# A change to a kernel

A Trainium2 kernel in raw Bass. Each change is traced through the code before it is run; then its result is given, and at the end why.

## The inputs

From the reference program:

~~~python
D_MODEL = 1024
BATCH = 1
SEQ = 256
DEPTH = 1
CHUNK = 64
N_META = 16
Q_BLOCK = 128
EPS = 1e-6
GLA_HEADS = 4
GLA_DK = 64
GLA_DV = 128
GLA_GATE_RANK = 16
GLA_TAU = 16.0
GLA_QK = GLA_HEADS * GLA_DK
GLA_VW = GLA_HEADS * GLA_DV
MLA_HEADS = 4
MLA_Q_RANK = 256
MLA_KV_RANK = 128
MLA_NOPE = 128
MLA_ROPE = 64
MLA_V = 128
MLA_OUT = MLA_HEADS * MLA_V
ROPE_BASE = 10000.0
D_MIX = GLA_VW + MLA_OUT
IN_WIDTHS = (GLA_QK, GLA_QK, GLA_VW, GLA_VW, GLA_GATE_RANK, MLA_Q_RANK, MLA_KV_RANK, MLA_ROPE)
D_IN = sum(IN_WIDTHS)
N_GROUPS = 8
EXPERTS_PER_GROUP = 8
N_EXPERTS = N_GROUPS * EXPERTS_PER_GROUP
TOP_K = 2
D_EXPERT = 512
MOE_BLOCK = 128
DEPTH_2 = 2
N_MEM = 256
N_MIXERS = 2
D_MIX_2 = D_MODEL
XA_HEADS = 4
XA_HEAD_DIM = D_MODEL // 16
D_XA = XA_HEADS * XA_HEAD_DIM
D_TOK = D_MIX_2 - D_XA
CONV_WIDTH = 3
ML_HEADS = 4
ML_HEAD_DIM = D_TOK // ML_HEADS
ML_CHUNK = 64
QK_CONV_WIDTH = 4
D_FF = 256 * int(math.ceil(8 * D_MODEL / 3 / 256))
LN_EPS = 1e-5
def setup_inputs(seed=0):
    out = dict(first_inputs(seed))
    for name, value in second_inputs(seed + 1).items():
        if name != "x":
            out[name + "_2"] = value
    return out
def setup_inputs(seed=0):
    import zlib
    import numpy as np
    out = dict(_drawn_inputs(seed))
    spreads = {}
    factors = {'gla_out_norm': 17.936,
     'mla_q_norm': 5.203,
     'mla_kv_norm': 6.314,
     'router_group_b': 33.719,
     'router_expert_b': 21.985,
     'head_norm_g_2': 29.938,
     'gla_b_a': 3.688,
     'ffn_norm': 7.242}
    for name, (base, spread) in spreads.items():
        noise = np.random.default_rng([zlib.crc32(name.encode()), seed]).standard_normal(out[name].shape)
        drawn = base * np.exp(spread * noise) if base else spread * noise
        out[name] = __import__('jax').numpy.asarray(drawn.astype(out[name].dtype))
    for name, factor in factors.items():
        out[name] = (out[name] * factor).astype(out[name].dtype)
    return out
~~~

## The kernel

This version passes the check below. Parts that the changes do not touch are left out, as marked.

~~~python
import numpy as np
from contextlib import ExitStack
import concourse.bass as bass
from concourse import mybir
F32 = mybir.dt.float32
I32 = mybir.dt.int32
ALU = mybir.AluOpType
ACT = mybir.ActivationFunctionType
AX = mybir.AxisListType
P = 128
D = 1024
KD = D // P
S = 256
TT = S // P
META = 16
L = S + META
# ... lines 17 to 21 left out
GH, DK, DV = 4, 64, 128
RANK, TAU = 16, 16.0
MH, NOPE, ROPE, MV = 4, 128, 64, 128
# ... lines 25 to 28 left out
NG, EG, NE, DE = 8, 8, 64, 512
# ... lines 30 to 37 left out
SLOTS = 8
XCHUNKS = 3 * NE
XH, XD = 4, 64
NM = 256
TOK = 768
HH, HD = 4, 192
FF = 2816
FC = 256
NFC = FF // FC
ALPHA = 4.0 ** 0.25
CW, QW = 3, 4
class Chain:
    def __init__(self, sem):
        self.sem, self.n = sem, 0
    def __call__(self, eng, ins):
# ... lines 53 to 58 stand in the diff
    def __getattr__(self, name):
        return self.tiles[name]
def mid(ap, n):
    return ap.unsqueeze(2).broadcast_to([ap.shape[0], ap.shape[1], n])
def rep(ap, n):
    return ap.unsqueeze(1).broadcast_to([ap.shape[0], n, ap.shape[1]])
# ... lines 65 to 82 left out
class Front:
    def __init__(self, K, M, E, Y):
        self.K, self.M, self.E, self.Y, self.nc, self.ps, self.dram = K, M, E, Y, K.nc, K.ps, K.dram
        sem = K.sem
        self.ld = {n: sem("f_ld_" + n) for n in ("x0", "x1", "small", "params", "a", "lat", "k", "q", "v", "r", "out", "mem", "kv")}
        self.made, self.shown, self.masked = sem("f_made"), sem("f_shown"), sem("f_masked")
        self.turned, self.proj, self.gla, self.mla, self.mem, self.route = (
            sem("f_" + n) for n in ("turned", "proj", "gla", "mla", "mem", "route"))
# ... lines 91 to 93 left out
    def sync(self, sp):
        K, M, Y, ld, dram = self.K, self.M, self.Y, self.ld, self.dram
# ... lines 96 to 114 left out
        for half in range(2):
            lo = half * ROPE
# ... lines 117 to 144 left out
    def tensor(self, pe):
        K, M, Y, ps, ld = self.K, self.M, self.Y, self.ps, self.ld
        uS = M.uT
        us = M.uT[:, :, META:L]
# ... lines 149 to 195 left out
        for hh in range(MH):
# ... lines 197 to 213 left out
        for hh in range(MH):
# ... lines 215 to 253 left out
        for n, (b, lo) in enumerate(((3, 0), (3, S), (0, 0), (0, S))):
# ... lines 255 to 264 left out
        def scores(qt, bank, n):
            for hh in range(MH):
                b, lo = bank(hh)
# ... lines 268 to 279 left out
        def half(n):
# ... lines 281 to 316 left out
        for hh in range(MH):
# ... lines 318 to 363 left out
        K, M, ps = self.K, self.M, self.ps
# ... lines 365 to 367 left out
        K, M, Y, ps, ld, dram = self.K, self.M, self.Y, self.ps, self.ld, self.dram
# ... lines 369 to 430 left out
        for half in range(2):
# ... lines 432 to 491 left out
        K, M, ps, ld = self.K, self.M, self.ps, self.ld
# ... lines 493 to 650 left out
        for n, mark in ((0, M.x1), (1, M.x2)):
            i = v.tensor_tensor(mark[:, :, :], mark[:, :, :], M.pos[:, :, :], ALU.mult)
        c(i)
        for n, mark in ((0, M.x1), (1, M.x2)):
# ... lines 655 to 659 left out
        K, M, ps = self.K, self.M, self.ps
# ... lines 661 to 666 left out
        K, M, ps = self.K, self.M, self.ps
# ... lines 668 to 671 left out
        K, M = self.K, self.M
# ... lines 673 to 689 left out
        K.pc(g, g.affine_select(out=K.earlier[:, :], in_=K.ones[:, :], compare_op=ALU.is_gt, fill=0.0, base=0, pattern=[[1, P]],
                                channel_multiplier=-1))
# ... lines 692 to 716 left out
class Experts:
    def __init__(self, K, E, N, X, front):
        sem = K.sem
        self.front = front
        self.K, self.E, self.N, self.X, self.nc, self.ps = K, E, N, X, K.nc, K.ps
        self.spent = sem("e_spent")
# ... lines 723 to 735 left out
    def sync(self, sp):
        K, E = self.K, self.E
        src = [K.dram["expert_w_" + kind][0].rearrange("e (p k) n -> e p (k n)", p=P) for kind in ("gate", "up", "down")]
        for c in range(SLOTS, XCHUNKS):
            if c == 3 * QUAD * OVER_AT:
                used = self.over(sp)
# ... lines 742 to 755 left out
    def tensor(self, pe):
        K, E, N, ps = self.K, self.E, self.N, self.ps
# ... lines 758 to 801 left out
        for q in range(QUADS):
# ... lines 803 to 830 left out
            if q == OVER_AT - 1:
                x = q % 2
                used = self.over(pe)
# ... lines 834 to 851 left out
    def scalar(self, a):
        K, E, N, ps, dram = self.K, self.E, self.N, self.ps, self.K.dram
# ... lines 854 to 864 left out
        for q in range(QUADS):
# ... lines 866 to 881 left out
            if q == OVER_AT - 1:
                x = q % 2
                used = self.over(a)
# ... lines 885 to 895 left out
    def vector(self, v):
        K, E, N, ps = self.K, self.E, self.N, self.ps
# ... lines 898 to 925 left out
        for q in range(QUADS):
# ... lines 927 to 937 left out
            if q == OVER_AT - 1:
                x = q % 2
                used = self.over(v)
                with v.Fori(0, OVER_QUADS) as o:
                    with v.If(used > o * QUAD):
# ... lines 943 to 952 left out
                        v.tensor_tensor(E.hid[:, :], E.act[:, :], ps[:, 1, :], ALU.mult).then_inc(self.o_hid, 1)
# ... lines 954 to 958 left out
                choose(q + 2)
RING = 8
FPOS = 3 * NFC
AT_CONV = FPOS
# ... lines 963 to 975 stand in the diff
    cs = {n: sem("c_" + n) for n in ("qx", "gate", "pad", "b", "xs_mm", "xmax", "xp", "xt_mm", "xt_out", "xo_mm", "xo_out",
                                     "xy_mm", "xy_out")}
    ls = {n: sem("l_" + n) for n in ("qx", "gates", "na", "lf", "em_in", "em", "row", "pad", "conv", "silu", "va", "og", "xs_mm",
                                     "xmax", "xp", "xt_mm", "xt_out", "xo_mm", "xo_out", "xy_mm", "xy_out", "bc_mm", "col_mm",
                                     "col", "wt", "masked", "sc_mm", "pt", "num_mm", "hv", "hroot", "ogg", "y", "y_mm", "y_out")}
    front = Front(K, M, E, Y)
    moe = Experts(K, E, N, X, front)
    W = X.ring
    wg = [dram["ffn_w_gate_2"][n // 2, n % 2].rearrange("(k p) n -> p k n", p=P) for n in range(4)]
    wu = [dram["ffn_w_up_2"][n // 2, n % 2].rearrange("(k p) n -> p k n", p=P) for n in range(4)]
    wd = [dram["ffn_w_down_2"][n // 2, n % 2].rearrange("(f p) n -> p f n", p=P) for n in range(4)]
# ... lines 987 to 992 left out
    E, QE = CW - 1, QW - 1
    SC = XD ** -0.5
    w8 = lambda i: W[:, i % RING, :].rearrange("p (k c) -> p k c", k=KD)
    w2 = lambda i: W[:, i % RING, :].rearrange("p (f c) -> p f c", f=2)
    yb = lambda t, m: ps[:, 4 + 2 * t + m, :]
# ... lines 998 to 1003 left out
    def wait_chunk(pe, i):
        pe.wait_ge(arrived[i % RING], 16 * (i // RING + 1))
    with nc.Block() as block:
        @block.sync
        def _(sp):
            def load(i, dst, src):
                if i >= RING:
                    sp.wait_ge(s["spent"], i - RING + 1)
                elif i == 0:
                    sp.wait_ge(moe.spent, XCHUNKS - QUAD)
                sp.dma_start(dst, src).then_inc(arrived[i % RING], 16)
# ... lines 1015 to 1025 stand in the diff
            front.sync(sp)
            moe.sync(sp)
            ffn(0)
            for n, c in enumerate(CONV):
                load(AT_CONV + n, w8(AT_CONV + n), wc[:, :, c * FC:(c + 1) * FC])
            out_weights(0, AT_CONV + 10)
            ffn(1)
            ffn(2)
            load(AT_LSTM, w8(AT_LSTM), wl[:, :, 4 * TOK + 2 * HH:4 * TOK + GQ])
            for n in range(12):
                load(AT_LSTM + 1 + n, w8(AT_LSTM + 1 + n), wl[:, :, n * FC:(n + 1) * FC])
            out_weights(1, AT_LSTM + 13)
            ffn(3)
            for t in range(TT):
                sp.wait_ge(s["rows"], 7 * TT - TT + t + 1)
                sp.dma_start(out[t * P:(t + 1) * P, :], h[:, t, :]).then_inc(s["stored"], 16)
# ... lines 1042 to 1112 stand in the diff
                    for k in range(KD):
                        mm = pe.matmul(ps[:, bank, f2 * S:(f2 + 1) * S], w8(i)[:, k, f2 * P:(f2 + 1) * P], N.xT[:, k, :],
                                       start=(k == 0), stop=(k == KD - 1))
                mm.then_inc(s["spent"], 1)
            def scores(a, layer):
                pe.wait_ge(a["qx"], 2)
                for n in range(TT * XH):
                    t, hh = divmod(n, XH)
                    mm = pe.matmul(ps[:, 4 + n // 2, (n % 2) * NM:(n % 2 + 1) * NM], X.qx[:, hh, t * P:(t + 1) * P],
                                   K.memk[:, layer, hh, :], start=True, stop=True)
                mm.then_inc(a["xs_mm"], 1)
# ... lines 1124 to 1130 left out
            def attend(a, layer):
                pe.wait_ge(a["xt_out"], 1)
                for n in range(TT * XH):
                    t, hh = divmod(n, XH)
                    for m in range(2):
                        mm = pe.matmul(ps[:, 4, n * XD:(n + 1) * XD], X.xpT[:, n, m, :], K.memv[:, layer, m, hh * XD:(hh + 1) * XD],
# ... lines 1137 to 1144 left out
            def out_project(at, tail):
                for t in range(TT):
                    for m in range(2):
                        for n, kk in enumerate(OUT_K):
# ... lines 1149 to 1151 left out
                            for k2 in range(2):
                                mm = pe.matmul(yb(t, m), X.mixT[:, 2 * kk + k2, t * P:(t + 1) * P],
# ... lines 1154 to 1188 left out
            def lstm():
# ... lines 1190 to 1211 left out
                for hh in range(HH):
                    mm = pe.matmul(ps[:, 6 + hh // 2, (hh % 2) * S:(hh % 2 + 1) * S], X.rowsel[:, hh, :], X.Mr[:, :],
# ... lines 1214 to 1220 left out
                def token_group(i, bank):
                    wait_chunk(pe, i)
                    for t in range(TT):
                        for k in range(KD):
                            mm = pe.matmul(ps[:, bank, t * FC:(t + 1) * FC], N.xT[:, k, t * P:(t + 1) * P], w8(i)[:, k, :],
# ... lines 1226 to 1235 left out
                PART = [(0, 1, 0), (2, 1, 64), (3, 4, 0), (5, 4, 64)]
# ... lines 1237 to 1239 left out
                for st in range(TT):
                    for hh in range(HH):
                        o = ps[:, 4 + hh // 2, (hh % 2) * S:(hh % 2 + 1) * S] if st == 0 else ps[:, 6, hh * P:(hh + 1) * P]
                        A, B, lo = PART[hh]
# ... lines 1244 to 1246 left out
                        mm = pe.matmul(o, kb[:, st * P:(st + 1) * P], qb[:, st * P:S], start=False, stop=True)
# ... lines 1248 to 1251 left out
                for t in range(TT):
                    for hh in range(HH):
                        o = ps[:, 4 + 2 * t + hh // 2, (hh % 2) * 256:(hh % 2) * 256 + HD + 1]
                        for st in range(t + 1):
                            mm = pe.matmul(o, X.wt[:, st, hh, t * P:(t + 1) * P], X.va[:, st, hh, :], start=(st == 0), stop=(st == t))
# ... lines 1257 to 1261 left out
                pe.wait_ge(ls["va"], 3)
                for t in range(TT):
                    pe.wait_ge(ls["y"], t + 1)
                    if t == 0:
                        pe.wait_ge(ls["og"], 3)
                    for m in range(6):
                        i = pe.transpose(ps[:, 2 * t + m // 4, (m % 4) * P:(m % 4 + 1) * P], X.hh[:, t, m * P:(m + 1) * P], K.ident[:, :])
                    i.then_inc(ls["y_mm"], 1)
                def tail(n):
                    if n == 1:
                        pe.wait_ge(ls["y_out"], TT)
# ... lines 1273 to 1289 stand in the diff
            def load_rows(j):
                a.wait_ge(s["rows"], TT * j)
                a.dma_start(N.b[:, :], rowb(j).partition_broadcast(P)).then_inc(moe.ld_rows, 16)
                a.dma_start(N.g[:, :], rowg(j).partition_broadcast(P)).then_inc(moe.ld_rows, 16)
            def norm(j):
# ... lines 1295 to 1301 stand in the diff
            def spread(j, t):
                a.wait_ge(s["turned"], 4 * j + 2 * t + 2)
                for k in range(4):
                    src = ps[:, 2 * t + 1, k * P:(k + 1) * P]
                    dst = N.xT[:, 4 + k, t * P:(t + 1) * P]
                    if j:
                        i = a.activation(dst, src, ACT.Identity, scale=gT(j, 4 + k), bias=bT(j, 4 + k))
                    else:
                        i = a.activation(dst, src, ACT.Copy, scale=gT(j, 4 + k))
                i.then_inc(s["xt_a"], 1)
            def warm_root():
# ... lines 1313 to 1333 stand in the diff
                a.wait_ge(q["xmax"], 1)
                for n in range(TT * XH):
                    a.activation(X.xp[:, n, :], ps[:, 4 + n // 2, (n % 2) * NM:(n % 2 + 1) * NM], ACT.Exp, bias=X.xmx[:, n:n + 1],
                                 scale=SC, accum_out=X.xsum[:, n:n + 1]).then_inc(q["xp"], 1)
            def p_out(q):
                a.wait_ge(q["xt_mm"], 1)
                a.activation(X.xpT[:, :, :, :].rearrange("p n m t -> p (n m t)"), ps[:, 4:8, :].rearrange("p b n -> p (b n)"),
                             ACT.Copy).then_inc(q["xt_out"], 1)
            def conv():
                def gate(g):
                    a.wait_ge(s["spent"], AT_CONV + 2 * g + 2)
# ... lines 1345 to 1384 left out
            for t in range(TT):
                a.wait_ge(moe.summed, TT * (QUADS - 1) + t + 1)
                K.ac(a, a.activation(N.junk[:, :], h[:, t, :], ACT.Square, accum_out=N.ss[:, t:t + 1]))
                a.activation(N.root[:, t:t + 1], N.ss[:, t:t + 1], ACT.Sqrt, bias=K.eps[:, 0:1], scale=1.0 / D).then_inc(s["sumsq"], 1)
# ... lines 1389 to 1392 left out
            ffn(1, 2)
            ffn(2, 3)
            lstm()
            ffn(3, 5)
        @block.vector
        def _(v):
            c = lambda i: K.vc(v, i)
# ... lines 1400 to 1406 stand in the diff
                    c(v.scalar_tensor_tensor(out=hm, in0=yb(t, m), scalar=scale, in1=hm, op0=ALU.mult, op1=ALU.add))
                    c(v.bn_stats(N.stats[:, t, m, :], hm))
                v.bn_aggr(N.mv[:, t, :], N.stats[:, t, :, :]).then_inc(s["mv"], 1)
            def scaled(j, t):
                v.wait_ge(s["root"], TT * (j - 1) + t + 1)
                c(v.reciprocal(N.root[:, t:t + 1], N.root[:, t:t + 1]))
                for m in range(2):
                    hm = h[:, t, m * 512:(m + 1) * 512]
                    v.tensor_scalar(hm, hm, N.mv[:, t, 0:1], N.root[:, t:t + 1], ALU.subtract, ALU.mult).then_inc(s["zn"], 1)
            def spread(j, t):
                v.wait_ge(s["turned"], 4 * j + 2 * t + 1)
                for k in range(4):
                    src = ps[:, 2 * t, k * P:(k + 1) * P]
                    dst = N.xT[:, k, t * P:(t + 1) * P]
                    if j:
                        i = v.tensor_scalar(dst, src, gT(j, k), bT(j, k), ALU.mult, ALU.add)
                    else:
                        i = v.tensor_scalar(dst, src, gT(j, k), None, ALU.mult)
                i.then_inc(s["xt_v"], 1)
            def rows(j):
                v.wait_ge(moe.ld_rows, 16 if j == 0 else 16 + 32 * j)
                for t in range(TT):
                    if j < 6:
                        v.wait_ge(s["turned"], 4 * j + 2 * t + 2)
                    else:
                        v.wait_ge(s["zn"], 4 * j + 2 * t + 2)
                    if j:
                        c(v.tensor_tensor(h[:, t, :], h[:, t, :], N.g[:, :], ALU.mult))
                        v.tensor_tensor(h[:, t, :], h[:, t, :], N.b[:, :], ALU.add).then_inc(s["rows"], 1)
                    else:
                        v.tensor_tensor(h[:, t, :], h[:, t, :], N.g[:, :], ALU.mult).then_inc(s["rows"], 1)
            def norm(j, scale, last):
# ... lines 1439 to 1461 stand in the diff
                v.tensor_copy(X.qx[:, 0::2, :], src[0:64, :, :]).then_inc(q["qx"], 1)
                v.tensor_copy(X.qx[:, 1::2, :], src[64:128, :, :]).then_inc(q["qx"], 1)
            def highest(q):
                v.wait_ge(q["xs_mm"], 1)
                c(v.tensor_reduce(X.xmx[:, :], ps[:, 4:8, :].rearrange("p b (n m) -> p (b n) m", n=2), AX.X, ALU.max))
                v.tensor_scalar(X.xmx[:, :], X.xmx[:, :], -SC, None, ALU.mult).then_inc(q["xmax"], 1)
            def attended(q):
                v.wait_ge(q["xp"], TT * XH)
                c(v.reciprocal(X.xsum[:, :], X.xsum[:, :]))
                v.wait_ge(q["xo_mm"], 1)
                v.tensor_tensor(X.xo[:, :, :].rearrange("p t (h e) -> p (t h) e", h=XH),
                                ps[:, 4, :].rearrange("p (n e) -> p n e", e=XD), mid(X.xsum[:, :], XD), ALU.mult).then_inc(q["xo_out"], 1)
            def turned_out(q):
                v.wait_ge(q["xy_mm"], 1)
# ... lines 1476 to 1481 stand in the diff
                    v.wait_ge(s["spent"], at + 2 * g + 3)
                    v.tensor_tensor(X.pad[:, 2 * g:2 * g + 2, E:E + S], X.cg[:, 2 * g:2 * g + 2, :],
                                    ps[:, (2 + 2 * g) % 4, :].rearrange("p (j t) -> p j t", j=2), ALU.mult).then_inc(cs["pad"], 1)
                    v.wait_ge(cs["pad"], g + 1)
                    for m in (2 * g, 2 * g + 1):
                        c(v.tensor_scalar(X.cv[:, m, :], X.pad[:, m, E:E + S], cw(m, E), None, ALU.mult))
                        for q in range(E):
                            c(v.scalar_tensor_tensor(out=X.cv[:, m, :], in0=X.pad[:, m, q:q + S], scalar=cw(m, q),
                                                     in1=X.cv[:, m, :], op0=ALU.mult, op1=ALU.add))
                def gated(g):
                    v.wait_ge(s["spent"], at + 8 + g)
# ... lines 1493 to 1496 left out
                product(1)
                product(2)
                attended(cs)
                gated(0)
                turned_out(cs)
                gated(1)
                gated(2)
# ... lines 1504 to 1510 stand in the diff
                c(v.tensor_scalar(X.fx[:, :], ps[0:HH, 0, S:2 * S], X.bg[:, 1:2], None, ALU.add))
                v.scalar_tensor_tensor(out=X.fe[:, :], in0=X.fx[:, :], scalar=-1.0, in1=X.fx[:, :], op0=ALU.mult,
                                       op1=ALU.min).then_inc(ls["na"], 1)
                def padded(g):
                    v.wait_ge(s["spent"], at + 2 + g)
                    v.tensor_copy(X.pad[:, 2 * g:2 * g + 2, QE:QE + S], ps[:, (2 + g) % 4, :].rearrange("p (j t) -> p j t", j=2))\
                     .then_inc(ls["pad"], 1)
                    v.wait_ge(ls["pad"], g + 1)
# ... lines 1519 to 1526 left out
                def values(n):
                    v.wait_ge(s["spent"], at + 8 + n)
                    for t in range(TT):
                        lo = n * FC
# ... lines 1531 to 1552 left out
                v.tensor_copy(X.col[:, :], ps[:, 5, 0:16]).then_inc(ls["col"], 1)
# ... lines 1554 to 1569 left out
                den = X.den[:, :, 0]
# ... lines 1571 to 1594 left out
                norm(5, 1.0 / ALPHA, at + 17)
            front.vector(v)
            moe.vector(v)
            for t in range(TT):
                v.wait_ge(s["sumsq"], t + 1)
                c(v.reciprocal(N.root[:, t:t + 1], N.root[:, t:t + 1]))
                for m in range(2):
                    hm = h[:, t, m * 512:(m + 1) * 512]
# ... lines 1603 to 1619 stand in the diff
            g.wait_ge(ls["wt"], TT * HH)
            g.affine_select(out=X.wt[:, 0, :, 0:P], in_=X.wt[:, 0, :, 0:P], compare_op=ALU.is_ge, fill=0.0, base=0,
                            pattern=[[0, HH], [1, P]], channel_multiplier=-1).then_inc(ls["masked"], 1)
            g.affine_select(out=X.wt[:, 1, :, P:S], in_=X.wt[:, 1, :, P:S], compare_op=ALU.is_ge, fill=0.0, base=0,
                            pattern=[[0, HH], [1, P]], channel_multiplier=-1).then_inc(ls["masked"], 1)
            g.wait_ge(ls["og"], 3)
            for t in range(TT):
                i = g.tensor_tensor(X.og[:, t, :], X.og[:, t, :], X.hg[:, :], ALU.mult)
            i.then_inc(ls["ogg"], 1)
def place(nc, into, prefix, at, end, **shapes):
    for name, (shape, dt) in shapes.items():
        into.tiles[name] = nc.alloc_sbuf_tensor_at(prefix + name, list(shape), dt, offset=at)
        at += -(-int(np.prod(shape[1:])) * 4 // 32) * 32
        assert at <= end, (name, at - end)
    return at
def f(*shape):
    return (shape, F32)
def network(nc, dram, out):
    K = Kit()
    K.nc, K.dram = nc, dram
    with ExitStack() as ctx:
        K.sem = lambda name: ctx.enter_context(nc.semaphore(name))
        K.vc, K.ac, K.pc = Chain(K.sem("v_chain")), Chain(K.sem("a_chain")), Chain(K.sem("p_chain"))
        K.ps = ctx.enter_context(nc.psum_tensor("banks", [P, 8, 512], F32))
        base = -(-nc.sbuf_base // 32) * 32
        size = (nc.sbuf_usable_end - base) // 128 * 128
        ctx.enter_context(nc.sbuf_tensor("arena", [P, size // 4], F32))
        end = base + size
# ... lines 1648 to 1650 left out
        at = place(nc, K, "c_", c1, end, memv=f(P, 2, TT, XH * XD))
        N, E, M, X, Y = Kit(), Kit(), Kit(), Kit(), Kit()
        at = place(nc, N, "n_", at, end, lnT=f(P, 170), stats=f(P, TT, 2, 6), mv=f(P, TT, 2), root=f(P, TT), ss=f(P, TT), warm=f(P, 1))
        at = place(nc, K, "k_", at, end, gate=f(P, 2, TT), slot=f(P, 2, TT), slotq=f(P, QUADS, 2 * TT),
                   table=((1, OVER_QUADS * QUAD + 1), I32))
        work = place(nc, E, "e_", at, end, fng=f(P, KD))
        A = end - SLOTS * 16384
        T = [A + n * 16384 for n in range(SLOTS)]
# ... lines 1659 to 1681 left out
        w2 = place(nc, M, "w_", w1, A, vM=f(P, GH * DV), kem=f(P, 2, 4, 2 * META))
# ... lines 1683 to 1701 left out
              e32=f(P, NE), off=f(P, NE))
        n1 = place(nc, N, "n_", low, A, lnr=f(104, P), cqr=f(66, P))
        n1 = place(nc, E, "e_", n1, A, one=f(P, 4, TT, P), pick=f(P, TT, P), mix=f(P, TT, P), mixT=f(P, 2, TT, P), act=f(P, DE),
                   xT=f(P, 2, KD, P), hid=f(P, DE), hT=f(P, 4, P), y=f(P, D))
# ... lines 1706 to 1717 stand in the diff
        whole(K, M, E, N, X, Y, out)
_INS = ['x', 'meta_tokens', 'mix_norm', 'w_in', 'gla_w_a2', 'gla_b_a', 'gla_out_norm', 'mla_q_norm', 'mla_w_qb',
        'mla_kv_norm', 'mla_w_kvb', 'w_out', 'ffn_norm', 'router_group_w', 'router_group_b', 'router_expert_w',
        'router_expert_b', 'expert_w_gate', 'expert_w_up', 'expert_w_down', 'final_norm', 'mem_2', 'ln_g_2', 'ln_b_2',
# ... lines 1722 to 1729 left out
def kernel(**inputs):
# ... lines 1731 to 1735 left out
    dram = {name: nc.dram_tensor("in_" + name, a.shape, mybir.dt.from_np(a.dtype), kind="ExternalInput").ap()
# ... lines 1737 to 1741 left out
~~~

## The check

Each version is built for the chip and then run in the instruction-level simulator with its race detector on. The run must end, and the outputs must be finite and agree with the reference within bounds. A version can fail by a data race, a semaphore race, a deadlock, NaN or inf, wrong values, a read of memory that it has not written, or a refusal by the build. The simulator fills memory that was never written with NaN and refuses most reads of bytes that still belong to an earlier tile.

## Change 1, to the kernel above

~~~diff
--- before.py
+++ after.py
@@ -53,6 +53,10 @@
         self.n += 1
         ins.then_inc(self.sem, 1)
         eng.wait_ge(self.sem, self.n)
+    def mark(self, ins):
+        self.n += 1
+        ins.then_inc(self.sem, 1)
+        return self.n
 class Kit:
     def __init__(self):
         self.tiles = {}
@@ -963,13 +967,21 @@
 AT_FFN = [0, FPOS + 14, 2 * FPOS + 14, 3 * FPOS + 31]
 AT_LSTM = 3 * FPOS + 14
 CHUNKS = 4 * FPOS + 31
-def gate_at(c):
-    return 2 * c if c < 2 else 5 + 3 * (c - 2)
-def down_at(c):
-    return 4 + 3 * c if c < NFC - 1 else FPOS - 1
+SUMS = 4
+SUM_AT = [0, 36, 69, 104]
+BANK_AT = [0, 0, 6, 9, 15, 21, 24]
+GU = {1: (0, 0), 2: (1, 0), 4: (1, 256), 6: (2, 0), 7: (2, 256), 5: (3, 0), 3: (3, 256)}
+DB = {1: 0, 2: 1, 6: 2, 5: 3, 3: 4, 7: 5, 4: 6}
+def sum_slot(n, x):
+    return (SUM_AT[n] + x) % SUMS
+def sum_before(n, x):
+    order = [(m, y) for m in range(4) for y in range(FPOS)]
+    for m, y in reversed(order[:order.index((n, x))]):
+        if sum_slot(m, y) == sum_slot(n, x):
+            return m, y
 def whole(K, M, E, N, X, Y, out):
     nc, ps, sem, dram, h = K.nc, K.ps, K.sem, K.dram, K.h
-    names = ("spent", "half", "act", "hid", "bank", "mv", "root", "zn", "turned", "xt_v", "xt_a", "rows", "sumsq", "stored",
+    names = ("spent", "used", "sum", "post", "hsum", "tx", "lone", "kept", "act", "hid", "bank", "mv", "root", "zn", "turned", "xt_v", "xt_a", "rows", "sumsq", "stored",
              "ld_lstm")
     s = {n: sem("s_" + n) for n in names}
     arrived = [sem(f"s_arrived{n}") for n in range(RING)]
@@ -1015,11 +1027,11 @@
             def ffn(n):
                 at = AT_FFN[n]
                 for c in range(NFC):
-                    load(at + gate_at(c), w8(at + gate_at(c)), wg[n][:, :, c * FC:(c + 1) * FC])
-                    load(at + gate_at(c) + 1, w8(at + gate_at(c) + 1), wu[n][:, :, c * FC:(c + 1) * FC])
-                    if c:
-                        load(at + down_at(c - 1), w2(at + down_at(c - 1)), wd[n][:, 2 * c - 2:2 * c, :])
-                load(at + FPOS - 1, w2(at + FPOS - 1), wd[n][:, 2 * NFC - 2:2 * NFC, :])
+                    load(at + 2 * c, w8(at + 2 * c), wg[n][:, :, c * FC:(c + 1) * FC])
+                    load(at + 2 * c + 1, w8(at + 2 * c + 1), wu[n][:, :, c * FC:(c + 1) * FC])
+                for c in range(NFC):
+                    i = at + 2 * NFC + c
+                    load(i, w2(i), wd[n][:, 2 * c:2 * c + 2, :])
             def out_weights(l, at):
                 for n, kk in enumerate(OUT_K):
                     load(at + n, w2(at + n), wo[l][:, 2 * kk:2 * kk + 2, :])
@@ -1042,71 +1054,94 @@
             sp.wait_ge(s["stored"], 16 * TT)
         @block.tensor
         def _(pe):
-            def turn(j):
-                for t in range(TT):
-                    for b in range(2):
-                        pe.wait_ge(s["zn"], 4 * j + 2 * t + b + 1)
-                        for k in range(4):
-                            i = pe.transpose(ps[:, 2 * t + b, k * P:(k + 1) * P], h[:, t, (4 * b + k) * P:(4 * b + k + 1) * P],
-                                             K.ident[:, :])
-                        i.then_inc(s["turned"], 1)
+            def turn(j, t):
+                for b in range(2):
+                    pe.wait_ge(s["zn"], 4 * j + 2 * t + b + 1)
+                    for k in range(4):
+                        i = pe.transpose(ps[:, 2 * t + b, k * P:(k + 1) * P], h[:, t, (4 * b + k) * P:(4 * b + k + 1) * P],
+                                         K.ident[:, :])
+                    i.then_inc(s["turned"], 1)
             def wait_x(j, k):
                 if k == 0:
                     pe.wait_ge(s["xt_v"], TT * (j + 1))
                 if k == 4:
                     pe.wait_ge(s["xt_a"], TT * (j + 1))
             def ffn(n, j):
-                at = AT_FFN[n]
-                def gate_up(c):
-                    b = c % 2
+                at, t0, t1 = AT_FFN[n], slice(0, P), slice(P, S)
+                def product(c, p):
+                    bank, lo = GU[p]
+                    bank += 4 if c % 2 == 0 else 0
+                    for which in range(2):
+                        i = at + 2 * c + which
+                        w, m = w8(i), N.sums[:, sum_slot(n, 2 * c + which), :, :].rearrange("p j (k f) -> p j k f", k=4)
+                        for k in range(4):
+                            a, b = {1: (w[:, k, 0:P], N.xT[:, k, t0]), 2: (w[:, 4 + k, 0:P], N.xT[:, 4 + k, t0]),
+                                    3: (m[:, 3, k, :], N.xT[:, 4 + k, t1]), 4: (w[:, 4 + k, P:FC], N.xs[:, 3, k, :]),
+                                    5: (m[:, 0, k, :], N.xs[:, 0, k, :]), 6: (m[:, 1, k, :], N.xs[:, 1, k, :]),
+                                    7: (m[:, 2, k, :], N.xs[:, 2, k, :])}[p]
+                            mm = pe.matmul(ps[:, bank, lo + which * P:lo + (which + 1) * P], a, b, start=(k == 0), stop=(k == 3))
+                        if p == 1 and which:
+                            mm.then_inc(s["lone"], 1)
+                        if p == 6:
+                            mm.then_inc(s["used"], 1)
+                        if p == 4:
+                            mm.then_inc(s["spent"], 1)
+                def plain(c):
+                    wait_chunk(pe, at + 2 * c)
+                    wait_chunk(pe, at + 2 * c + 1)
                     if c >= 2:
-                        pe.wait_ge(s["hid"], 2 * NFC * n + 2 * c - 2)
-                    for f2 in range(2):
-                        for which in range(2):
-                            i = at + gate_at(c) + which
-                            if f2 == 0:
-                                wait_chunk(pe, i)
-                            for k in range(KD):
-                                if c == 0 and f2 == 0 and which == 0:
-                                    wait_x(j, k)
-                                mm = pe.matmul(ps[:, 2 * b + f2, which * S:(which + 1) * S], w8(i)[:, k, f2 * P:(f2 + 1) * P],
-                                               N.xT[:, k, :], start=(k == 0), stop=(k == KD - 1))
-                            if f2:
-                                mm.then_inc(s["spent"], 1)
-                        if f2 == 0:
-                            mm.then_inc(s["half"], 1)
-                def down(c):
-                    i = at + down_at(c)
-                    wait_chunk(pe, i)
-                    pe.wait_ge(s["hid"], 2 * NFC * n + 2 * c + 2)
-                    for f2 in range(2):
-                        for t in range(TT):
-                            for m in range(2):
-                                mm = pe.matmul(yb(t, m), N.hT[:, c % 2, f2, t * P:(t + 1) * P], w2(i)[:, f2, m * 512:(m + 1) * 512],
-                                               start=(c == 0 and f2 == 0), stop=False)
-                    mm.then_inc(s["spent"], 1)
-                gate_up(0)
-                gate_up(1)
-                down(0)
+                        pe.wait_ge(s["post"], NFC * n + c - 1)
+                    product(c, 1)
+                    product(c, 2)
+                def mixed(c):
+                    pe.wait_ge(s["sum"], FPOS * n + 2 * c + 2)
+                    for p in (3, 5, 7, 6, 4):
+                        product(c, p)
+                def down(c, p):
+                    i, q = at + 2 * NFC + c, c % 4
+                    w, m = w2(i), N.sums[:, sum_slot(n, 2 * NFC + c), :, :]
+                    a, b = {1: (N.hT[:, c, 0, :], w[:, 0, 0:512]), 2: (N.hT[:, c, 2, :], w[:, 1, 0:512]),
+                            3: (N.hs[:, q, 3, :], w[:, 1, 512:D]), 4: (N.hT[:, c, 3, :], m[:, 3, :]),
+                            5: (N.hs[:, q, 0, :], m[:, 0, :]), 6: (N.hs[:, q, 1, :], m[:, 1, :]), 7: (N.hs[:, q, 2, :], m[:, 2, :])}[p]
+                    mm = pe.matmul(ps[:, DB[p], :], a, b, start=(c == 0), stop=(c == NFC - 1))
+                    if p == 4:
+                        mm.then_inc(s["spent"], 1)
+                    elif c == NFC - 1:
+                        mm.then_inc(s["bank"], 1)
+                def wait_down(c):
+                    wait_chunk(pe, at + 2 * NFC + c)
+                    pe.wait_ge(s["sum"], FPOS * n + 2 * NFC + c + 1)
+                    pe.wait_ge(s["hsum"], NFC * n + c + 1)
+                turn(j, 0)
+                pe.wait_ge(s["xt_v"], TT * j + 1)
+                pe.wait_ge(s["xt_a"], TT * j + 1)
+                plain(0)
+                turn(j, 1)
+                plain(1)
+                pe.wait_ge(s["tx"], n + 1)
+                mixed(0)
+                mixed(1)
                 for c in range(2, NFC):
-                    gate_up(c)
-                    if c < NFC - 1:
-                        down(c - 1)
-                for c in (NFC - 2, NFC - 1):
-                    wait_chunk(pe, at + down_at(c))
-                for t in range(TT):
-                    for m in range(2):
-                        for c in (NFC - 2, NFC - 1):
-                            if t == 0 and m == 0:
-                                pe.wait_ge(s["hid"], 2 * NFC * n + 2 * c + 2)
-                            for f2 in range(2):
-                                mm = pe.matmul(yb(t, m), N.hT[:, c % 2, f2, t * P:(t + 1) * P],
-                                               w2(at + down_at(c))[:, f2, m * 512:(m + 1) * 512],
-                                               start=False, stop=(c == NFC - 1 and f2 == 1))
-                            if t == 1 and m == 1:
-                                mm.then_inc(s["spent"], 1)
-                        if 2 * t + m < 3:
-                            mm.then_inc(s["bank"], 1)
+                    plain(c)
+                    mixed(c)
+                pe.wait_ge(s["post"], NFC * n + NFC - 1)
+                for c in range(2):
+                    wait_down(c)
+                    for p in (1, 2, 6, 5):
+                        down(c, p)
+                pe.wait_ge(s["post"], NFC * n + NFC)
+                for c in range(2):
+                    for p in (3, 7, 4):
+                        down(c, p)
+                for c in range(2, NFC - 2):
+                    wait_down(c)
+                    for p in (1, 2, 6, 5, 3, 7, 4):
+                        down(c, p)
+                wait_down(NFC - 2)
+                wait_down(NFC - 1)
+                for p in (1, 2, 6, 5, 3, 7, 4):
+                    down(NFC - 2, p)
+                    down(NFC - 1, p)
             def group(i, bank):
                 wait_chunk(pe, i)
                 for f2 in range(2):
@@ -1273,17 +1308,15 @@
                 out_project(at + 13, tail)
             front.tensor(pe)
             moe.tensor(pe)
-            turn(0)
             ffn(0, 0)
-            turn(1)
+            for t in range(TT):
+                turn(1, t)
             conv()
-            turn(2)
             ffn(1, 2)
-            turn(3)
             ffn(2, 3)
-            turn(4)
+            for t in range(TT):
+                turn(4, t)
             lstm()
-            turn(5)
             ffn(3, 5)
         @block.scalar
         def _(a):
@@ -1295,7 +1328,7 @@
                 for t in range(TT):
                     a.wait_ge(s["mv"], TT * (j - 1) + t + 1)
                     a.activation(N.root[:, t:t + 1], N.mv[:, t, 1:2], ACT.Sqrt, bias=K.eps[:, 3:4]).then_inc(s["root"], 1)
-                    if t == 1 and j < 6:
+                    if t == 0 and j < 6:
                         spread(j, 0)
                 if j < 6:
                     spread(j, 1)
@@ -1313,21 +1346,27 @@
                 a.activation(N.warm[:, :], K.eps[:, 3:4], ACT.Sqrt)
             def ffn(n, j, first=False):
                 at = AT_FFN[n]
-                load_rows(j + 1)
                 if first:
                     a.dma_start(X.bg[:, :], dram["b_gates_2"][0].rearrange("(j h) -> h j", h=HH), allow_slow_non_contiguous=True).then_inc(s["ld_lstm"], 16)
                     a.dma_start(X.hg[:, :], dram["head_norm_g_2"][0].rearrange("h d -> (h d)").partition_broadcast(P)).then_inc(s["ld_lstm"], 16)
                     a.dma_start(X.wgate[:, :, :], wl[:, :, 4 * TOK:4 * TOK + 2 * HH]).then_inc(ls["gates"], 16)
+                def keep(c):
+                    base = 4 if c % 2 == 0 else 0
+                    a.wait_ge(s["lone"], NFC * n + c + 1)
+                    a.activation(N.p1[:, c % 2, :, :], ps[:, base, 0:FC].rearrange("p (w t) -> p w t", w=2), ACT.Copy).then_inc(s["kept"], 1)
+                keep(0)
+                keep(1)
                 for c in range(NFC):
-                    b = c % 2
-                    for f2 in range(2):
-                        if f2 == 0:
-                            a.wait_ge(s["half"], NFC * n + c + 1)
-                        else:
-                            a.wait_ge(s["spent"], at + gate_at(c) + 2)
-                        if c >= 2:
-                            a.wait_ge(s["hid"], 2 * NFC * n + 2 * (c - 2) + f2 + 1)
-                        a.activation(N.act[:, b, f2, :], ps[:, 2 * b + f2, 0:S], ACT.Silu).then_inc(s["act"], 1)
+                    a.wait_ge(s["post"], NFC * n + c + 1)
+                    if c >= 2:
+                        a.wait_ge(s["hid"], NFC * n + c - 1)
+                    a.activation(N.act[:, c % 2, :, :], N.cb[:, c % 2, :, 0, :], ACT.Silu).then_inc(s["act"], 1)
+                    if c < NFC - 2:
+                        keep(c + 2)
+                    if c == 2:
+                        load_rows(j + 1)
+                a.wait_ge(s["bank"], BANK_AT[j + 1] + 1)
+                a.activation(N.pd[:, :], ps[:, DB[1], :], ACT.Copy).then_inc(s["kept"], 1)
                 warm_root()
                 norm(j + 1)
             def exps(q):
@@ -1400,7 +1439,7 @@
             def sums(j, t, scale, last):
                 for m in range(2):
                     if 2 * t + m < 3:
-                        v.wait_ge(s["bank"], 3 * (j - 1) + 2 * t + m + 1)
+                        v.wait_ge(s["bank"], BANK_AT[j] + 2 * t + m + 1)
                     else:
                         v.wait_ge(s["spent"], last)
                     hm = h[:, t, m * 512:(m + 1) * 512]
@@ -1439,23 +1478,155 @@
                 sums(j, 0, scale, last)
                 scaled(j, 0)
                 sums(j, 1, scale, last)
+                spread(j, 0)
+                scaled(j, 1)
+                spread(j, 1)
+            def merged(n, j, scale, last):
+                add = lambda t, m, x: K.vc.mark(v.scalar_tensor_tensor(out=h[:, t, m * 512:(m + 1) * 512], in0=x, scalar=scale,
+                                                                       in1=h[:, t, m * 512:(m + 1) * 512], op0=ALU.mult, op1=ALU.add))
+                after = lambda n: v.wait_ge(K.vc.sem, n)
+                got = lambda n: v.wait_ge(s["bank"], BANK_AT[j] + n)
+                prod = lambda p: ps[:, DB[p], :]
+                stats = lambda t, m: v.bn_stats(N.stats[:, t, m, :], h[:, t, m * 512:(m + 1) * 512])
+                both = lambda o, x, y: K.vc.mark(v.tensor_tensor(N.ud[:, o, :], x, y, ALU.add))
+                got(1)
+                x = add(0, 0, prod(1))
+                got(3)
+                v.wait_ge(s["kept"], (NFC + 1) * (n + 1))
+                u2 = both(0, N.pd[:, :], prod(6))
+                after(x)
+                x = add(0, 0, prod(2))
+                got(4)
+                after(u2)
+                u4 = both(1, N.ud[:, 0, :], prod(5))
+                after(x)
+                stats(0, 0)
+                after(u4)
+                x = add(0, 1, N.ud[:, 1, :])
+                got(5)
+                after(x)
+                c(add_last(0, 1, prod(3), scale))
+                c(stats(0, 1))
+                v.bn_aggr(N.mv[:, 0, :], N.stats[:, 0, :, :]).then_inc(s["mv"], 1)
+                got(6)
+                u3 = both(2, N.ud[:, 0, :], prod(7))
+                after(u3)
+                x = add(1, 1, N.ud[:, 2, :])
+                y = add(1, 0, N.ud[:, 2, :])
+                scaled(j, 0)
+                after(x)
+                x = add(1, 1, prod(5))
                 if j < 6:
                     spread(j, 0)
+                after(x)
+                stats(1, 1)
+                v.wait_ge(s["spent"], last)
+                after(y)
+                c(add_last(1, 0, prod(4), scale))
+                c(stats(1, 0))
+                v.bn_aggr(N.mv[:, 1, :], N.stats[:, 1, :, :]).then_inc(s["mv"], 1)
                 scaled(j, 1)
                 if j < 6:
                     spread(j, 1)
-                rows(j)
-            def ffn(n, j):
+            def add_last(t, m, x, scale):
+                hm = h[:, t, m * 512:(m + 1) * 512]
+                return v.scalar_tensor_tensor(out=hm, in0=x, scalar=scale, in1=hm, op0=ALU.mult, op1=ALU.add)
+            def weight_sums(n, x):
+                i, before = AT_FFN[n] + x, sum_before(n, x)
+                if before:
+                    m, y = before
+                    if y < 2 * NFC:
+                        v.wait_ge(s["used"], 2 * NFC * m + y + 1)
+                    else:
+                        v.wait_ge(s["spent"], AT_FFN[m] + y + 1)
+                wait_chunk(v, i)
+                o = N.sums[:, sum_slot(n, x), :, :]
+                if x < 2 * NFC:
+                    o, w = o.rearrange("p j (k f) -> p j k f", k=4), w8(i)
+                    a11, a12, a21, a22 = w[:, 0:4, 0:P], w[:, 4:8, 0:P], w[:, 0:4, P:FC], w[:, 4:8, P:FC]
+                    first = K.vc.mark(v.tensor_tensor(o[:, 0], a21, a22, ALU.add))
+                    v.tensor_tensor(o[:, 2], a11, a21, ALU.subtract)
+                    v.wait_ge(K.vc.sem, first)
+                    c(v.tensor_tensor(o[:, 1], o[:, 0], a11, ALU.subtract))
+                    v.tensor_tensor(o[:, 3], a12, o[:, 1], ALU.subtract).then_inc(s["sum"], 1)
+                else:
+                    w = w2(i)
+                    b11, b12, b21, b22 = w[:, 0, 0:512], w[:, 0, 512:D], w[:, 1, 0:512], w[:, 1, 512:D]
+                    first = K.vc.mark(v.tensor_tensor(o[:, 0], b12, b11, ALU.subtract))
+                    v.tensor_tensor(o[:, 2], b22, b12, ALU.subtract)
+                    v.wait_ge(K.vc.sem, first)
+                    c(v.tensor_tensor(o[:, 1], b22, o[:, 0], ALU.subtract))
+                    v.tensor_tensor(o[:, 3], b21, o[:, 1], ALU.subtract).then_inc(s["sum"], 1)
+            def token_sums(n, j):
+                v.wait_ge(s["xt_v"], TT * (j + 1))
+                v.wait_ge(s["xt_a"], TT * (j + 1))
+                b11, b12, b21, b22 = N.xT[:, 0:4, 0:P], N.xT[:, 0:4, P:S], N.xT[:, 4:8, 0:P], N.xT[:, 4:8, P:S]
+                first = K.vc.mark(v.tensor_tensor(N.xs[:, 0], b12, b11, ALU.subtract))
+                v.tensor_tensor(N.xs[:, 2], b22, b12, ALU.subtract)
+                v.wait_ge(K.vc.sem, first)
+                c(v.tensor_tensor(N.xs[:, 1], b22, N.xs[:, 0], ALU.subtract))
+                v.tensor_tensor(N.xs[:, 3], b21, N.xs[:, 1], ALU.subtract).then_inc(s["tx"], 1)
+            def ffn(n, j, again=False):
                 at = AT_FFN[n]
+                def post(cc):
+                    v.wait_ge(s["spent"], at + 2 * cc + 2)
+                    if n or cc:
+                        v.wait_ge(s["post"], NFC * n + cc)
+                    if cc >= 2:
+                        v.wait_ge(s["act"], NFC * n + cc - 1)
+                        v.wait_ge(s["hid"], NFC * n + cc - 1)
+                    base = 4 if cc % 2 == 0 else 0
+                    prod = lambda p: ps[:, base + GU[p][0], GU[p][1]:GU[p][1] + 256].rearrange("p (w t) -> p w t", w=2)
+                    u = lambda i: N.us[:, i, :, :]
+                    o = lambda f2, t: N.cb[:, cc % 2, 2 * f2 + t, :, :]
+                    v.wait_ge(s["kept"], (NFC + 1) * n + cc + 1)
+                    one = N.p1[:, cc % 2, :, :]
+                    u2 = K.vc.mark(v.tensor_tensor(u(0), one, prod(6), ALU.add))
+                    v.tensor_tensor(o(0, 0), one, prod(2), ALU.add)
+                    v.wait_ge(K.vc.sem, u2)
+                    u3 = K.vc.mark(v.tensor_tensor(u(1), u(0), prod(7), ALU.add))
+                    u4 = K.vc.mark(v.tensor_tensor(u(2), u(0), prod(5), ALU.add))
+                    v.wait_ge(K.vc.sem, u3)
+                    v.tensor_tensor(o(1, 1), u(1), prod(5), ALU.add)
+                    v.wait_ge(K.vc.sem, u4)
+                    v.tensor_tensor(o(0, 1), u(2), prod(3), ALU.add)
+                    v.tensor_tensor(o(1, 0), u(1), prod(4), ALU.add).then_inc(s["post"], 1)
+                def hidden(cc):
+                    v.wait_ge(s["act"], NFC * n + cc + 1)
+                    v.tensor_tensor(N.hT[:, cc, :, :], N.act[:, cc % 2, :, :], N.cb[:, cc % 2, :, 1, :], ALU.mult).then_inc(s["hid"], 1)
+                def hidden_sums(cc):
+                    v.wait_ge(s["hid"], NFC * n + cc + 1)
+                    if cc >= 4:
+                        v.wait_ge(s["spent"], at + 2 * NFC + cc - 3)
+                    o, x = N.hs[:, cc % 4], N.hT[:, cc]
+                    first = K.vc.mark(v.tensor_tensor(o[:, 0], x[:, 1], x[:, 3], ALU.add))
+                    v.tensor_tensor(o[:, 2], x[:, 0], x[:, 1], ALU.subtract)
+                    v.wait_ge(K.vc.sem, first)
+                    c(v.tensor_tensor(o[:, 1], o[:, 0], x[:, 0], ALU.subtract))
+                    v.tensor_tensor(o[:, 3], x[:, 2], o[:, 1], ALU.subtract).then_inc(s["hsum"], 1)
+                token_sums(n, j)
+                if not again:
+                    weight_sums(n, 0)
+                    weight_sums(n, 1)
+                weight_sums(n, 2)
+                weight_sums(n, 3)
                 for cc in range(NFC):
-                    b = cc % 2
-                    for f2 in range(2):
-                        v.wait_ge(s["act"], 2 * NFC * n + 2 * cc + f2 + 1)
-                        if cc >= 2:
-                            v.wait_ge(s["spent"], at + down_at(cc - 2) + 1)
-                        v.tensor_tensor(N.hT[:, b, f2, :], N.act[:, b, f2, :], ps[:, 2 * b + f2, S:2 * S],
-                                        ALU.mult).then_inc(s["hid"], 1)
-                norm(j + 1, 0.5 / ALPHA, at + FPOS)
+                    post(cc)
+                    weight_sums(n, 2 * cc + 4)
+                    weight_sums(n, 2 * cc + 5)
+                    hidden(cc)
+                    if cc == 0:
+                        rows(j)
+                    if cc >= NFC - 2:
+                        for m in range(2):
+                            hidden_sums(2 * (cc - NFC + 2) + m)
+                for cc in range(4, NFC):
+                    weight_sums(n, 2 * NFC + cc)
+                    hidden_sums(cc)
+                if n == 1:
+                    weight_sums(2, 0)
+                    weight_sums(2, 1)
+                merged(n, j + 1, 0.5 / ALPHA, at + FPOS)
             def queries(q, bank, at):
                 v.wait_ge(s["spent"], at + 1)
                 src = ps[:, bank, :].rearrange("p (j t) -> p j t", j=2)
@@ -1476,6 +1647,8 @@
                 v.tensor_copy(X.mixT[:, 6:8, :], ps[:, 5, :].rearrange("p (m t) -> p m t", m=2)).then_inc(q["xy_out"], 1)
             def conv():
                 at = AT_CONV
+                rows(1)
+                c(v.memset(X.pad[:, :, 0:QE], 0.0))
                 queries(cs, 0, at)
                 def product(g):
                     v.wait_ge(cs["gate"], g + 1)
@@ -1504,7 +1677,11 @@
                 norm(2, 1.0 / ALPHA, at + 14)
             def lstm():
                 at = AT_LSTM
+                rows(4)
                 queries(ls, 1, at)
+                v.memset(X.va[:, :, :, HD:HD + 1], 1.0)
+                for hh in range(HH):
+                    v.tensor_copy(X.rowsel[:, hh, :], K.ident[0:HH, hh:hh + 1].broadcast_to([HH, P]))
                 v.wait_ge(s["ld_lstm"], 32)
                 c(v.memset(X.pad[:, :, 0:QE], 0.0))
                 c(v.tensor_scalar(X.ar[:, :], ps[0:HH, 0, 0:S], X.bg[:, 0:1], None, ALU.add))
@@ -1603,17 +1780,13 @@
                     v.tensor_scalar(hm, hm, N.root[:, t:t + 1], None, ALU.mult).then_inc(s["zn"], 1)
             spread(0, 0)
             spread(0, 1)
-            rows(0)
-            v.memset(X.pad[:, :, 0:QE], 0.0)
-            v.memset(X.va[:, :, :, HD:HD + 1], 1.0)
-            for hh in range(HH):
-                v.tensor_copy(X.rowsel[:, hh, :], K.ident[0:HH, hh:hh + 1].broadcast_to([HH, P]))
             ffn(0, 0)
             conv()
             ffn(1, 2)
-            ffn(2, 3)
+            ffn(2, 3, again=True)
             lstm()
             ffn(3, 5)
+            rows(6)
         @block.gpsimd
         def _(g):
             front.gpsimd(g)
@@ -1706,12 +1879,15 @@
         place(nc, N, "n_", A - 4096, A, g=f(P, D))
         n1 = place(nc, X, "x_", low, A, b=f(P, D))
         place(nc, X, "x_", work, low, xT=f(P, KD, S))
-        place(nc, X, "x_", n1, A - 4096, act=f(P, 2, 2, S), hT=f(P, 2, 2, S), mixT=f(P, KD, S), qx=f(XD, XH, S), xo=f(P, TT, XH * XD),
-              xmx=f(P, TT * XH), xsum=f(P, TT * XH), wgate=f(P, KD, 2 * HH), bg=f(HH, 2), hg=f(P, TOK), fx=f(HH, S), fe=f(HH, S),
-              ar=f(HH, S), Mr=f(HH, S), em=f(HH, S), col=f(P, 16), den=f(P, TT * HH, 1), hst=f(P, 8, 6), hmv=f(P, 8, 2), hrs=f(P, 8), og=f(P, TT, TOK))
+        place(nc, X, "x_", n1, A - 4096, mixT=f(P, KD, S), qx=f(XD, XH, S), xo=f(P, TT, XH * XD),
+              og=f(P, TT, TOK), room=f(P, 3, 512), xmx=f(P, TT * XH), xsum=f(P, TT * XH), wgate=f(P, KD, 2 * HH), bg=f(HH, 2), hg=f(P, TOK), fx=f(HH, S), fe=f(HH, S),
+              ar=f(HH, S), Mr=f(HH, S), em=f(HH, S), col=f(P, 16), den=f(P, TT * HH, 1), hst=f(P, 8, 6), hmv=f(P, 8, 2), hrs=f(P, 8))
+        place(nc, X, "x_", n1, A - 4096, act=f(P, 2, 4, P), cb=f(P, 2, 4, 2, P), us=f(P, 3, 2, P), xs=f(P, 4, 4, P), p1=f(P, 2, 2, P))
+        place(nc, X, "x_", n1 + 4096, A - 4096, ud=f(P, 3, 512), pd=f(P, 512))
+        place(nc, X, "x_", T[4], end, sums=f(P, SUMS, 4, 512), hT=f(P, NFC, 4, P), hs=f(P, 4, 4, P))
         place(nc, X, "x_", T[4], end, xp=f(P, TT * XH, NM), xpT=f(P, TT * XH, 2, P), pad=f(P, 12, S + QW - 1), cv=f(P, 12, S),
               qkh=f(64, 4, S), rowsel=f(HH, HH, P), wt=f(P, TT, HH, S), va=f(P, TT, HH, HD + 1))
-        N.xT, N.b, N.act, N.hT = X.xT, X.b, X.act, X.hT
+        N.xT, N.b, N.act, N.hT, N.cb, N.us, N.xs, N.ud, N.sums, N.hs, N.p1, N.pd = X.xT, X.b, X.act, X.hT, X.cb, X.us, X.xs, X.ud, X.sums, X.hs, X.p1, X.pd
         X.hh = X.pad[:, :, :].rearrange("p i t -> p (i t)")[:, 0:TT * TOK].rearrange("p (t n) -> p t n", t=TT)
         X.cg = X.wt[:, :, :, :].rearrange("p a b t -> p (a b) t")[:, 0:6, :]
         N.junk = X.xp[:, 0:4, :].rearrange("p n m -> p (n m)")
~~~

### Trace

1. Hunks in order.
- `Chain.mark`: increments without waiting, returns the count.
- Constants: `SUMS`, `SUM_AT`, `BANK_AT`, `GU`, `DB`, slot helpers; semaphores `used sum post hsum tx lone kept` replace `half`.
- Sync: all gate/up chunks load first, then the downs.
- PE: `turn(j, t)`; each FFN uses seven products per chunk, banks 0-7.
- Scalar: `keep` fills `p1`, a copy after the chunk loop fills `pd`; Silu reads `cb`; `load_rows` moves to c == 2.
- Vector: `merged`, `weight_sums`, `token_sums`, `post`, `hidden`, `hidden_sums`; `rows(j)` and the pad/va/rowsel setup move.
- Layout: new tiles overlay `mixT`..`room` and T[4]..end.

2. Is the gate/up algebra right? `o[0]=a21+a22`=S1, `o[2]=a11-a21`=S3, `o[1]=S1-a11`=S2, `o[3]=a12-S2`=S4. For tokens T1=b12-b11, T3=b22-b12, T2=b22-T1, and `xs[3]`=b21-T2, which is -T4. `post` forms U2=P1+P6, U3=U2+P7, U4=U2+P5; outputs P1+P2, U4+P3, U3+P4, U3+P5. The sign of P4 agrees with `xs[3]`. This is Winograd's form.

3. Down: the `hT` index is 2*f2+t, so A11=0, A21=1, A12=2, A22=3. `x[:,1]+x[:,3]`, `x[:,0]-x[:,1]` and `x[:,2]-o[1]` give S1, S3, S4. Weights give T1, T3, T2, -T4. `merged` adds P1 and P2 to (0,0), U4+P3 to (0,1), U3+P5 to (1,1), U3+P4 to (1,0). Correct.

4. Counts. With NFC=11, FPOS=33, each FFN raises `bank` six times in the order p=1,2,6,5,3,7. Conv and lstm raise it three times, as the old formula `3 * (j - 1)` requires. Running sums before j=1..6 are 0,6,9,15,21,24, equal to `BANK_AT`. `spent` rises twice per gate/up chunk pair (22) and once per down (11), reaching at+33. `kept` is 11+1 per FFN, as both waits assume.

5. Sum slots. x=0..3 come first, then 2cc+4 and 2cc+5 reach x=25, then 26..32: in order. x=4 waits `used` >= 1, incremented by p=6, after 3,5,7 have read the sums. x=26 waits `spent` at+23, i.e. down(0). That needs `hsum` 2, which Vector issues at cc=9, and `post` 11, issued at cc=10; both precede x=26. Down(9) waits on sum 33, whose slot was c=6: done. `hidden_sums(4)` waits at+23 too. No cycle.

6. Prefetch into the next FFN. `weight_sums(2, 0)`: 69%4=1; predecessor (1,29), since (36+29)%4=1, so it waits `spent` 47+30. x=1 waits 47+31=78, down c=8. PE reaches c=8 without `merged`. Chunk 80 loads after spent 73. All reachable; `again=True` avoids a repeat.

7. Can the ring overwrite a chunk while Vector still reads it? The load waits `spent`, PE's p=4 comes after `pe.wait_ge(s["sum"], ...)`, and that sum is Vector's last read of the chunk. `o[2]` has no wait of its own, but it precedes the incrementing instruction in Vector's strict FIFO. Closed.

8. Banks. c even uses 4-7, odd 0-3. plain(0) writes 4,5; turn(j,1) writes 2,3; plain(1) writes 0,1 only after both spreads of t=0 (`TT * j + 1`). mixed(1) writes 1,2,3 after `tx`, which follows all spreads. plain(c) waits `post` of c-2, and that post waited `kept`. P1 sits alone in its bank, so Scalar's `keep` does not share one with PE's later writes. Down writes 0-3 after ten posts, 4-6 after eleven.

9. After `merged(j=3)`, turn(3,0) writes 0,1 and plain(0) writes 4,5 while Vector may still read P5 (bank 3) and P4 (bank 6). P1, P2, P3, P7 were read before `scaled(j, 0)`, and `turn` waits its `zn`. Disjoint. turn(3,1) on banks 2,3 waits for `scaled(j, 1)`, after P5.

10. `pd`: Scalar waits `bank` +1 and reads bank 0; Vector after `got(1)` reads the same bank in `add(0, 0, prod(1))`. Nothing orders these two reads. The Trainium skill's PSUM page says that two engines reading one bank and quadrant together raise a collision on silicon. Both are reads, so no data dependence is broken; whether the race detector counts read against read is not shown. This stays open. Writes are safe: PE's next write to bank 0 follows `zn`, which follows Vector's `kept` wait.

11. Two PSUM operands in one Vector instruction? Each `post` line pairs one product with `p1` or `us`; `both` pairs one with `pd` or `ud`; `scalar_tensor_tensor` takes `h` as its other. Legal.

12. Overlays from n1. act 0..4096, cb ..12288, us ..15360, xs ..23552, p1 ..25600. mixT+qx+xo+og+room = 8192+4096+2048+6144+6144 = 26624, so `xmx`, `wgate`, `bg`, `hg` are untouched. `ud`+`pd` occupy 4096..12288, exactly cb. Scalar's `pd` write follows PE's last P1, which follows `hsum` 11 and all `hidden` reads of cb. T[4]: 32768+22528+8192 = 63488 <= 65536.

13. Moved initialisation. The `pad` memset is chained in `conv`, before `product`; lstm keeps its own. `va` and `rowsel` are written after `rows(4)`, which waits for PE's turn(4), so PE's `hs`/`hT` reads are over. They precede `fx` and everything Vector feeds onward from there. The wait before the `rowsel` matmul is left out; its operand `Mr` needs the gate results `ar`/`fx` that Vector writes later in FIFO. `N.junk` overlays sum slot 0, but Vector's `sumsq` wait precedes `weight_sums`.

14. `rows`: 0 in ffn(0), 1 in conv, 2, 3, lstm 4, ffn(3) 5, then 6. Scalar's `load_rows(j + 1)` at c == 2 waits TT*(j+1), met by `rows(j)` at cc == 0, while Silu(2) needs only post 3. rows(6) waits `zn` 26 and 28 and ld_rows 208 = 16+32*6. No cycle.

15. Buffer parity: `post(cc)` waits `act` and `hid` to cc-1, freeing cb. `keep(c + 2)` follows post(c), freeing `p1`. Silu(c) waits hid c-1, freeing `act`. In `merged`, `h` chains are held by `after`, and (1,0) by `after(y)`.

16. Algebra, counts, banks and overlays close. The riskiest new access is the T[4] sums overlay, closed by the `used`/`spent` waits in `weight_sums` and the `turned` wait in `rows`. The residual risk is the unordered read pair on bank 0 in step 10, a bank conflict if the detector counts reads. The forecast is a pass.

Verdict before the run: it passes the check (chance of passing: 69 in 100).

### Result

The version failed with a data race.

~~~text
PsumBankConflict: PSUM bank conflict (core 0): Activation READ(banks) and the earlier DVE READ(banks) both use PSUM bank 0, partitions 0-31, and nothing orders them: the earlier instruction is DVE instruction #647 and engine Activation is only synchronized with DVE instructions through #646.
Prior Instruction I-9860 : DVE TensorScalarPtr wait:S[s_bank]>=1 out=[dt.float32@c_h_56_set:[[2048, 128], [1, 512]]] in=[dt.float32@banks_set:[[4096, 128], [1, 512]], 0.35355339059327373, dt.float32@c_h_56_set:[[2048, 128], [1, 512]]] op0=AluOpType.mult reverse0=False op1=AluOpType.add reverse1=False apply_transpose=False is_tensor_scalar_addr=False is_scalar_tensor_tensor=True is_tensor_tensor_scan=False negate_second_output=False  update:S[v_chain]++1
Current Instruction I-8332 : ACT Activation wait:S[s_bank]>=1 out=[dt.float32@x_pd_226_set:[[512, 128], [1, 512]]] in=[dt.float32@banks_set:[[4096, 128], [1, 512]], 0, 1, 0] func=ActivationFunctionType.Copy  update:S[s_kept]++1
~~~

## Trying a fix

Step 10 left this open: DVE #647 is `add(0, 0, prod(1))`, the Activation read is the copy into `N.pd`, both on bank 0 after `s["bank"]`. Vector needs its existing `kept` wait before that first add, so its read follows Scalar's copy.

~~~diff
--- before.py
+++ after.py
@@ -1491,7 +1491,7 @@
                 both = lambda o, x, y: K.vc.mark(v.tensor_tensor(N.ud[:, o, :], x, y, ALU.add))
                 got(1)
+                v.wait_ge(s["kept"], (NFC + 1) * (n + 1))
                 x = add(0, 0, prod(1))
                 got(3)
-                v.wait_ge(s["kept"], (NFC + 1) * (n + 1))
                 u2 = both(0, N.pd[:, :], prod(6))
                 after(x)
~~~

The copy raises `kept` to 12 * (n + 1), and Vector now reads bank 0 only after that. Scalar's copy needs only `bank` and work finished before `merged`, so no cycle arises. `post` already waits `kept`, so the gate products lack this slip. No count or space changes. The remaining risk is a later fault, in the overlays or the moved initialisation, that this stop hid. Chance of passing: 80 in 100.

The patched version passed the check.

The run confirms the cause and the absence of a wait cycle; the patched version was not run on a chip. The patch cures the fault: the `kept` wait puts Scalar's copy before Vector's read of the bank. It gives up only the overlap of Vector's first add with that copy. The add could instead read `N.pd` after the same wait, leaving bank 0's P1 to Scalar alone.

## Why change 1 failed

The deciding rule is in the Trainium skill's PSUM page: two engines may not use one bank and quadrant at once, reads against reads included. Before the change, Scalar's `act` copies in an FFN read banks 0 to 3, while Vector's sums at the FFN's end read banks 4 to 7; in the chunks, the `act` wait put Vector's read after Scalar's.

A chip could be harmed too: the page measured `PSUM_COLLISION` for overlapping Scalar and Vector reads, with mostly wrong data.

The trace in hindsight. Step 10 found the exact pair. It then weighed the matter as data dependence ("Both are reads, so no data dependence is broken") and left open whether reads count. There was ground to judge it beforehand: the PSUM page it cited says that reads against reads are included. Step 16 then counted banks among what closes, which is false of bank 0. It named the T[4] sums overlay as the riskiest access, called an established unordered pair a "residual risk" and forecast a pass.

The change itself shows a safe form. In `post`, Vector takes P1 only from `N.p1`, Scalar's copy, and no other product shares that bank, as step 8 partly noted. `merged` has a copy too, `pd`, yet reads `prod(1)` directly as well. The counts in steps 4, 6 and 12, recounted, hold: six `bank` increments per FFN, `spent` 78 at down c=8, 63488 bytes. The pass of the patched version is consistent with the other closures.

To carry over. When a change makes Scalar copy a PSUM bank to SBUF for Vector, check that Vector has no direct read of that bank left unordered with the copy. Two accesses by different engines to one bank and quadrant that nothing orders are a conflict, and two reads count even though no data depends on their order.
